# A change to a kernel

A Trainium2 kernel in Tile. Each change is traced through the code before it is run; then its result is given, and at the end why.

## The inputs

From the reference program:

~~~python
D_MODEL = 1024
BATCH = 1
SEQ = 256
DEPTH = 1
MIX_WIDTH = D_MODEL
HEAD_DIM = 64
SWA_Q_HEADS = 8
SWA_KV_HEADS = 2
SWA_GROUP = SWA_Q_HEADS // SWA_KV_HEADS
WINDOW = 128
BLOCK = 128
DIFF_HEADS = 4
DIFF_VDIM = 2 * HEAD_DIM
Q_BLOCK = 128
SWA_Q_COLS = SWA_Q_HEADS * HEAD_DIM
SWA_KV_COLS = SWA_KV_HEADS * HEAD_DIM
DIFF_QK_COLS = DIFF_HEADS * 2 * HEAD_DIM
DIFF_V_COLS = DIFF_HEADS * DIFF_VDIM
IN_COLS = SWA_Q_COLS + 2 * SWA_KV_COLS + 2 * DIFF_QK_COLS + DIFF_V_COLS
SWA_OUT = SWA_Q_HEADS * HEAD_DIM
DIFF_OUT = DIFF_HEADS * DIFF_VDIM
MEM_LEN = 256
CROSS_HEADS = 4
CROSS_HEAD_DIM = D_MODEL // CROSS_HEADS
D_FF = 4 * D_MODEL
ROPE_THETA = 10000.0
NORM_EPS = 1e-5
DEPTH_2 = 2
D_FF_2 = 2816
N_EVEN = (DEPTH_2 + 1) // 2
N_ODD = DEPTH_2 // 2
N_ADA = 9
EPS = 1e-6
NEG_INF = -1e30
CONV_WIDTH = 512
CONV_GROUPS = 8
CONV_TAPS = 3
MLA_HEADS = 8
MLA_NOPE = 64
MLA_ROPE = 32
MLA_V = 64
Q_LORA = 256
KV_LORA = 128
HY_IN = 3 * CONV_WIDTH + Q_LORA + KV_LORA + MLA_ROPE
def setup_inputs(seed=0):
    out = dict(first_inputs(seed))
    for name, value in second_inputs(seed + 1).items():
        if name != "x":
            out[name + "_2"] = value
    return out
def setup_inputs(seed=0):
    import zlib
    import numpy as np
    out = dict(_drawn_inputs(seed))
    spreads = {}
    factors = {'g_mix': 3.006,
     'sinks': 7.919,
     'lambda_q1': 3.711,
     'lambda_k2': 8.0,
     'g_diff': 4.324,
     'g_cross': 8.0,
     'g_mem': 8.0,
     'g_mlp': 3.185,
     'g_final': 2.747,
     'norm_g_2': 5.022,
     'final_g_2': 8.43,
     'hy_q_norm_2': 60.353,
     'hy_kv_norm_2': 64.0,
     'nsa_cmp_pe_2': 57.976,
     'nsa_gate_b_2': 64.0,
     'nsa_cmp_w1_2': 3.115}
    for name, (base, spread) in spreads.items():
        noise = np.random.default_rng([zlib.crc32(name.encode()), seed]).standard_normal(out[name].shape)
        drawn = base * np.exp(spread * noise) if base else spread * noise
        out[name] = __import__('jax').numpy.asarray(drawn.astype(out[name].dtype))
    for name, factor in factors.items():
        out[name] = (out[name] * factor).astype(out[name].dtype)
    return out
~~~

## The kernel

This version passes the check below. Parts that the changes do not touch are left out, as marked.

~~~python
import math
from collections import deque
from contextlib import ExitStack
import numpy as np
import concourse.bass as bass
import concourse.tile as tile
from concourse import mybir
import concourse._compat as _compat
def _warn_once_fixed(msg, *args, **kwargs):
    pass
_compat.warn_once_per_call_stack = _warn_once_fixed
_compat.log.warn_once_per_call_stack = _warn_once_fixed
F = mybir.dt.float32
R = mybir.dt.float32r
B16 = mybir.dt.bfloat16
I32 = mybir.dt.int32
AF = mybir.ActivationFunctionType
OP = mybir.AluOpType
AX = mybir.AxisListType
P = 128
S = 256
D = 1024
KD = D // P
DFF1 = 4096
DFF2 = 2816
NEG = -1e30
# ... lines 27 to 32 stand in the diff
def _units(seq):
    T, _, n = seq.shape
    per = 2048 // n
    assert T % per == 0
    u = seq.reshape(T // per, per, P, n).transpose(0, 2, 1, 3)
    return np.ascontiguousarray(u).reshape(T // per, P, per * n)
def pack_pairs(w):
    t = _tiles(w)
    K, M = t.shape[:2]
# ... lines 42 to 46 left out
def pack_rows(w, kk):
    K, M = w.shape
# ... lines 49 to 90 left out
    parts = [w[:, 1536:1920], z(64), w[:, 1920:1952], z(32)]
# ... lines 92 to 113 left out
    col = [cols(g("c_2")[0])]
# ... lines 115 to 125 left out
    row = np.concatenate([g("sinks")[0], g("lambda_q1")[0], g("lambda_k1")[0],
                          g("lambda_q2")[0], g("lambda_k2")[0], g("nsa_gate_b_2")[0]])
# ... lines 128 to 130 left out
def constants():
    p = np.arange(P)
    eye = np.eye(P, dtype=np.float32)
# ... lines 134 to 159 left out
    parts = [eye, perm64, permM, kz,
# ... lines 161 to 165 left out
        self.at, o = {}, 0
# ... lines 167 to 170 left out
COLP = Slices([("c", 8), ("g_mix", 8), ("g_cross", 8), ("g_mem", 8), ("g_mlp", 8), ("g_final", 8),
               ("final_g", 8), ("norm_g", 48), ("ada_b", 144), ("conv", 12), ("q_norm", 2),
               ("kv_norm", 1), ("g_diff", 1), ("pe", 32), ("w2k", 128), ("w2v", 128)])
ROWP = Slices([("sinks", 8), ("lq1", 64), ("lk1", 64), ("lq2", 64), ("lk2", 64), ("gate_b", 48)])
CST = Slices([("eye", 128), ("perm64", 128), ("permM", 128), ("kz", 32),
# ... lines 176 to 182 stand in the diff
        if j >= len(b) or (i < len(a) and i * len(b) <= j * len(a)):
# ... lines 184 to 189 left out
class Kernel:
    def __init__(self, tc, ctx, dram, out):
        self.tc, self.nc, self.dram, self.out = tc, tc.nc, dram, out
# ... lines 193 to 200 left out
    def g(self, name, dt=F, shape=None):
        return self.gp.tile(shape or [P, S], dt, name=name, tag="g")
    def w(self, name, shape, dt=F, tag=None, bufs=2):
        return self.work.tile(shape, dt, name=name, tag=tag or name, bufs=bufs)
    def t(self, name, shape=None, dt=F):
        return self.work.tile(shape or [P, S], dt, name=name, tag="t", bufs=9)
    def c(self, name, shape, dt=F):
        return self.const.tile(shape, dt, name=name, tag=name)
    def ps(self, name, shape, tag, bufs=2, dt=F):
        return self.psum.tile(shape, dt, name=name, tag=tag, bufs=bufs)
    def act(self, out, in_, func=AF.Copy, **k):
        return self.nc.scalar.activation(out, in_, func, **k)
# ... lines 213 to 218 left out
    def split(self, hi, lo, src):
        self.act(hi, src)
        self.nc.vector.tensor_tensor(lo, src, hi.bitcast(F), OP.subtract)
    def mm(self, out, lhsT, rhs, start=True, stop=True):
        self.nc.tensor.matmul(out, lhsT, rhs, start=start, stop=stop, skip_group_check=True)
    def mm3(self, out, w, x, start, stop, swap=False):
# ... lines 225 to 227 left out
            prod = [(xh, wh), (xh, wl), (xl, wh)]
# ... lines 229 to 295 stand in the diff
        total = npairs * kc * 2
        for s0 in range(0, total, sub_tiles):
            def fn(hi, lo, s0=s0):
                for t in range(s0, s0 + sub_tiles):
# ... lines 300 to 302 left out
                        state["ps"] = self.ps("mm", [P, 2, S], "mm")
# ... lines 304 to 312 left out
    def singles(self, name, x, kc, evac, nm=8):
        steps, state = [], {}
        for s0 in range(0, nm * kc, 8):
# ... lines 316 to 319 left out
                        state["ps"] = self.ps("mm", [P, S], "mm")
# ... lines 321 to 328 left out
    def rowsteps(self, name, x, width, evac, unit0=0, nk=8, kk=4, sub_k=2):
        steps, state = [], {}
        for k0 in range(0, nk, sub_k):
            def fn(hi, lo, k0=k0):
                if k0 == 0:
                    state["ps"] = [self.ps("mm", [P, 512], "mm") for _ in range(2)]
                for k in range(k0, k0 + sub_k):
                    o = (k - k0) * width
                    for tb in range(2):
                        t = slice(tb * P, tb * P + P)
                        self.mm3(state["ps"][tb][:, :width], (hi[:, o:o + width], lo[:, o:o + width]),
                                 (x[0](k)[:, t], x[1](k)[:, t]), start=k == 0, stop=k == nk - 1, swap=True)
                if k0 + sub_k == nk:
                    for tb in range(2):
                        evac(tb, state["ps"][tb])
# ... lines 344 to 412 stand in the diff
        return steps
    def h_alloc(self):
        hi = self.work.tile([P, KD, S], R, name="hhi", tag="hhi", bufs=1)
        lo = self.work.tile([P, KD, S], R, name="hlo", tag="hlo", bufs=1)
        self.h = (hi, lo)
    def h_dst(self):
        def dst(c):
            if c == 0:
                self.h_alloc()
            return self.h[0][:, c, :], self.h[1][:, c, :]
        return dst
    def h_src(self):
        return (lambda k: self.h[0][:, k, :], lambda k: self.h[1][:, k, :])
    def take(self, n):
        out = []
        while self.fill and (n > 0 or self.fill[0].unit is None):
            s = self.fill.popleft()
            out.append(s)
            if s.unit is not None:
                n -= 1
        return out
    def take_all(self, r):
        out = []
        while self.fill and self.fill[0].tag <= r:
            out.append(self.fill.popleft())
        return out
    def ada_steps(self, l):
        st = {}
        steps = []
        M = self.M[l]
        def unit(u):
            def fn(raw):
                if u == 0:
# ... lines 446 to 457 stand in the diff
                sb = self.w("adasb", [P, 512], tag="big", bufs=1)
                self.act(sb, st["ps"])
# ... lines 460 to 467 stand in the diff
                        self.nc.vector.tensor_add(
                            M[:, s, 4 * jh:4 * jh + 4], tp[:, :, 32 * g + r],
                            self.ada_b[:, l, s, 4 * jh:4 * jh + 4])
                for s in (2 * r, 2 * r + 1):
# ... lines 472 to 475 left out
                    elif s in (2, 8):
                        self.nc.vector.tensor_scalar(M[:, s, :], M[:, s, :], 0.5, None, op0=OP.mult)
            return fn
        for u in range(36):
            s = Step(unit(u), (f"ada{l}", u), raw=True)
            s.tag = 10 * l + min(u // 8, 4)
            steps.append(s)
# ... lines 483 to 488 stand in the diff
        ps = self.ps("sc", [P, 3, P], tag)
        if mask == "caus":
            self.mm(ps[:, 0:3:2, :], self.identb, self.mask[:, 0:3:2, :], start=True, stop=False)
        else:
            self.mm(ps, self.identb, self.mask, start=True, stop=False)
        self.mm(ps[:, 0, :], q[:, :P], kz[:, :P], start=False, stop=True)
        self.mm(ps[:, 1:3, :], q[:, P:], kz, start=False, stop=True)
        return ps
    def softmax(self, ps, sink=None, factor=None):
# ... lines 498 to 522 left out
        ps = self.ps("pT", [P, 3, P], "T")
# ... lines 524 to 531 left out
    def rope(self, ps, C, Sn, perm, scale):
        raw = self.t("ra")
        self.act(raw, ps)
        def fin(outs):
# ... lines 536 to 545 left out
    def split_out(self, ps, name, scale=None):
        hi, lo = self.g(name + "h", R), self.g(name + "l", R)
# ... lines 548 to 557 left out
        return t
# ... lines 559 to 569 stand in the diff
        self.kzm, self.cadd, self.cmul = k("kz"), k("cadd"), k("cmul")
        self.inv, self.sgn = k("inv"), k("sgn")
        self.norm_g = self.col("norm_g").rearrange("p (l s c) -> p l s c", l=2, s=3)
        self.ada_b = self.col("ada_b").rearrange("p (l s c) -> p l s c", l=2, s=9)
        self.mods = [self.c(f"M{l}", [P, 9, 8]) for l in range(2)]
        self.ones = self.c("ones", [P, P])
        nc.vector.memset(self.ones, 1.0)
        self.eps = {}
        for e in (1e-5, 1e-6):
# ... lines 579 to 606 stand in the diff
        two_pi = 2 * math.pi
# ... lines 608 to 614 left out
        for n in range(2):
            pos = self.t("posf")
# ... lines 617 to 628 left out
            self.act(kf, ang, AF.Abs)
# ... lines 630 to 635 stand in the diff
        d = self.w("lam", [P, 2], bufs=1)
        for n in range(2):
            t = self.w("lamt", [P, 64], bufs=1)
            nc.vector.tensor_mul(t, self.row(f"lq{n + 1}"), self.row(f"lk{n + 1}"))
            nc.vector.tensor_reduce(d[:, n:n + 1], t, AX.X, OP.add)
        self.act(d, d, AF.Exp)
        self.lam = self.c("lamc", [P, 1])
        nc.vector.tensor_sub(self.lam, d[:, 0:1], d[:, 1:2])
# ... lines 644 to 654 stand in the diff
        def mdst(c):
# ... lines 656 to 663 stand in the diff
        C = lambda: self.tab[0]
# ... lines 665 to 674 left out
        def fin_in(pr):
            def fn():
                al = slice(0, P)
                if pr == 0:
                    kz[0], kz[1] = self.zeroed("kz0", 0), self.zeroed("kz1", 1)
                    pend.pop((0, 0))([(slice(0, 64), kz[0]), (slice(64, P), kz[1])])
                    tp = self.ps("vaT", [P, 2, P], "T")
# ... lines 682 to 701 left out
        ins = self.pairs("w_in", h, KD, evac_in, npairs=7)
# ... lines 703 to 716 left out
        def sS(hd):
            def fn():
                j, kv = hd % 4, hd // 4
                ps = self.scores(qr[j], kz[kv], mask="swa")
                p, r = self.softmax(ps, sink=hd)
                self.scale_p(p, r)
                sw[hd] = p
            return Step(fn)
        def sT(hd):
            def fn():
                sw[hd] = self.transp(sw[hd])
            return Step(fn)
        def sP(hd, j, kv):
            def fn():
                if kv == 0:
                    sw["o"] = self.ps("o", [P, S], "O", bufs=1)
                v = lambda tb: va[0][:, tb * P + 64 * kv:tb * P + 64 * kv + 64]
                self.pv(sw["o"][64 * kv:64 * kv + 64, :], v(0), v(1), sw.pop(hd))
                if kv == 1:
                    o[j] = self.split_out(sw["o"], "o")
# ... lines 737 to 749 stand in the diff
        steps += msteps
        steps += merge(seq[cut:], att)
# ... lines 752 to 768 left out
            def fn():
                df[hd] = self.transp(df[hd])
# ... lines 771 to 800 left out
            def fn():
                tp = self.ps("odT", [P, 2, P], "T")
                od = dall["o"][hd]
                for tb in range(2):
                    nc.tensor.transpose(tp[:, tb, :], od[:, tb * P:tb * P + P], self.eye)
                o[4 + hd] = self.split_out(tp.rearrange("p a b -> p (a b)"), "o", scale=self.gd)
# ... lines 807 to 824 left out
        def evac_cv(half):
            def fn(tb, ps):
                for n in range(2):
                    t = cv[tb, 2 * half + n] = self.g("cv")
                    self.copy(t, ps[:, n * S:(n + 1) * S])
            return fn
        csteps = self.pairs("w_ck", hms, KD, evac_ck, npairs=4)
# ... lines 832 to 851 stand in the diff
                t = cq[2 * pr + m] = self.g("cq")
                self.act(t, ps[:, m, :], AF.Copy, scale=1.0 / 16)
        cqs = self.pairs("w_cq", h, KD, evac_cq, npairs=4)
# ... lines 855 to 870 left out
        def xT(hd):
            def fn():
                tp = self.ps("pT", [P, 2, S], "T")
# ... lines 874 to 882 left out
            def fn():
                t = xa.pop(hd)
                for dc in range(2):
                    ps = self.ps("o", [P, S], "O", bufs=1)
                    for n in range(2):
                        self.mm(ps, cv[n, hd][:, dc * P:dc * P + P], t[n], start=n == 0, stop=n == 1)
                    o[2 * hd + dc] = self.split_out(ps, "o")
            return Step(fn)
        xatt = []
        for n in range(4 + 2):
            if n < 4:
                xatt += [xS(n, 0), xS(n, 1)]
            if 1 <= n < 5:
                xatt += [xT(n - 1)]
            if 2 <= n:
                xatt += [xP(n - 2)]
# ... lines 899 to 906 stand in the diff
                t = self.t("ft")
# ... lines 908 to 910 left out
                self.split(gh, gl, t)
                gg[2 * pr + m] = (gh, gl)
# ... lines 913 to 942 stand in the diff
            self.act(s, ps[:, 0, :], AF.Silu)
            nc.vector.tensor_mul(s, ps[:, 1, :], s)
            gh, gl = self.g("gh", R), self.g("gl", R)
# ... lines 946 to 959 stand in the diff
        pend, q, kz, v = {}, {}, {}, {}
        tab = lambda: self.tab[1]
        def evac_z(pr, ps):
            for m in range(2):
                i = 2 * pr + m
                src = ps[:, m, :]
                if i < 3:
# ... lines 967 to 975 stand in the diff
                    c, b = divmod(i - 4, 3)
                    if b == 0:
                        t = z["u"] = self.t("cu")
                        self.act(t, src)
                    elif b == 1:
# ... lines 981 to 983 left out
                    else:
# ... lines 985 to 991 left out
                        hi, lo = self.g("yh", R), self.g("yl", R)
                        self.split(hi, lo, a)
                        y[c] = (hi, lo)
        zs = self.pairs("hy_in", h, KD, evac_z, npairs=8)
        def kr_fin():
            t = z["kr"] = self.g("krr")
            pend.pop("kr")([(slice(0, P), t)])
        def qdst(c):
            cqn[c] = (self.g("cqh", R), self.g("cql", R))
            return cqn[c]
# ... lines 1002 to 1013 stand in the diff
                pend[2 * pr + m] = self.rope(ps[:, m, :], *tab(), self.permM, scale)
        def fin_q(pr):
            def fn():
                for m in range(2):
                    t = q[2 * pr + m] = self.g("q")
                    pend.pop(2 * pr + m)([(slice(0, P), t)])
# ... lines 1020 to 1030 left out
                ps = self.ps("mm", [P, 512], "mm")
# ... lines 1032 to 1039 left out
        at, sw = [], {}
        def mS(hd):
            def fn():
                ps = self.scores(q[hd], kz[hd])
                p, r = self.softmax(ps)
                self.scale_p(p, r)
                sw[hd] = p
            return Step(fn)
        def mT(hd):
            def fn():
                sw[hd] = self.transp(sw[hd])
            return Step(fn)
        def mP(hd):
            def fn():
                e = hd % 2
                if e == 0:
                    sw["o"] = self.ps("o", [P, S], "O", bufs=1)
                vv = lambda tb: v[tb][hd // 4][:, (hd % 4) * 64:(hd % 4) * 64 + 64]
                self.pv(sw["o"][64 * e:64 * e + 64, :], vv(0), vv(1), sw.pop(hd))
# ... lines 1059 to 1074 stand in the diff
        out = []
        for n, s in enumerate(ss):
# ... lines 1077 to 1079 left out
    def nsa(self):
# ... lines 1081 to 1088 stand in the diff
        def evac_in(pr, ps):
            if pr == 0:
                for m in range(2):
                    t = kb[m] = [self.g("kb"), self.g("kb")]
                    src = ps[:, m, :]
# ... lines 1094 to 1107 left out
        ins = self.pairs("nsa_in", h, KD, evac_in, npairs=6)
        gate = {}
# ... lines 1110 to 1196 left out
        def cT(half):
            def fn():
                s = cmp.pop(("p", half))
                tp = self.ps("cT", [P, 2, P], "T")
                for tb in range(2):
                    nc.tensor.transpose(tp[:, tb, :], s[:, tb].rearrange("p j n -> p (j n)"), self.eye)
                t = cmp["pT", half] = self.g("cpT")
                self.copy(t, tp.rearrange("p a b -> p (a b)"))
            return Step(fn)
        sw = {}
        def nS(j, g, b):
            def fn():
                ps = self.scores(q[j], kz[b, g])
                gv = gate["g"].rearrange("p t (h b) -> p t h b", b=3)
                p, r = self.softmax(ps, factor=gv[:, :, 8 * g + j, 1 + b])
                self.scale_p(p, r)
                sw[j, g, b] = p
            return Step(fn)
        def nT(j, g, b):
            def fn():
                sw[j, g, b] = self.transp(sw[j, g, b])
            return Step(fn)
        def nP(j, g, b):
            def fn():
                if g == 0 and b == 0:
                    ps = sw["o"] = self.ps("o", [P, S], "O", bufs=1)
                    self.mm(ps, cmp["v"][j % 4 // 2][:, j % 2, :], cmp["pT", j // 4], start=True, stop=False)
                v = lambda tb: vt[tb][:, b * P + 64 * g:b * P + 64 * g + 64]
                self.pv(sw["o"][64 * g:64 * g + 64, :], v(0), v(1), sw.pop((j, g, b)), start=False, stop=b == 1)
                if g == 1 and b == 1:
                    o[j] = self.split_out(sw["o"], "o")
# ... lines 1228 to 1287 stand in the diff
    def __getitem__(self, i):
        return self.k.mods[self.l][i]
def emit(tc, dram, out):
    with ExitStack() as ctx:
        k = Kernel(tc, ctx, dram, out)
        ctx.enter_context(tc.manual_schedule())
        k.build()
def kernel(**inputs):
# ... lines 1296 to 1299 left out
    dram = {}
    for n, a in arrays.items():
        dram[n] = nc.dram_tensor(n, a.shape, mybir.dt.from_np(a.dtype), kind="ExternalInput").ap()
# ... lines 1303 to 1308 left out
~~~

## The check

Each version is built for the chip and then run in the instruction-level simulator with its race detector on. The run must end, and the outputs must be finite and agree with the reference within bounds. A version can fail by a data race, a semaphore race, a deadlock, NaN or inf, wrong values, a read of memory that it has not written, or a refusal by the build. The simulator fills memory that was never written with NaN and refuses most reads of bytes that still belong to an earlier tile. Tile gives a tile its slot at its first write; tiles of one tag take their slots in the order in which the code first writes them, while other ready work may be reordered; a deadlock over slots is found when the kernel is built.

## Change 1, to the kernel above

~~~diff
--- before.py
+++ after.py
@@ -27,6 +27,7 @@
 RAW_BUFS = 5
 SPLIT_BUFS = 5
 SPLIT_AHEAD = 3
+LEAD = 2
 def _tiles(w):
     K, M = w.shape
     return w.reshape(K // P, P, M // P, P).transpose(0, 2, 1, 3)
@@ -176,7 +177,7 @@
               ("cadd", 32), ("cmul", 32), ("inv", 2), ("sgn", 2)])
 class Step:
     def __init__(self, fn, unit=None, sub=None, raw=False):
-        self.fn, self.unit, self.sub, self.raw = fn, unit, sub, raw
+        self.fn, self.unit, self.sub, self.raw, self.late = fn, unit, sub, raw, 0
 def merge(a, b):
     out, i, j = [], 0, 0
     while i < len(a) or j < len(b):
@@ -229,67 +230,67 @@
         for n, (l, r) in enumerate(prod):
             self.mm(out, l, r, start=start and n == 0, stop=stop and n == 2)
     def stream_init(self, steps):
-        self.order, seen = [], None
+        entries, seen, nreg = [], None, 0
         for s in steps:
             if s.unit is not None and s.unit != seen:
-                self.order.append((s.unit, s.raw, []))
+                entries.append([(nreg + LEAD, 0) if s.raw else (nreg, 1), s.unit, s.raw, []])
+                nreg += not s.raw
                 seen = s.unit
             if s.sub is not None:
-                self.order[-1][2].append(s.sub)
+                entries[-1][3].append(s.sub)
+        self.order = sorted(range(len(entries)), key=lambda e: entries[e][0])
+        self.entries = entries
         self.live, self.raws, self.next_dma = 0, {}, 0
-        self.subs = [(u, n, len(o[2])) for u, o in enumerate(self.order) for n in range(len(o[2]))]
-        self.next_split, self.cur = 0, -1
+        self.subs = [(e, n, len(x[3])) for e, x in enumerate(entries) for n in range(len(x[3]))]
+        self.next_split = 0
         self.parts = {}
-    def issue(self):
-        while self.live < RAW_BUFS and self.next_dma < len(self.order):
-            (name, idx), raw, subs = self.order[self.next_dma]
+    def issue(self, upto=RAW_BUFS):
+        while self.live < upto and self.next_dma < len(self.order):
+            e = self.order[self.next_dma]
+            name, idx = self.entries[e][1]
             src = self.dram[name]
             n = src.shape[-1]
             t = self.rawp.tile([P, 2048], F, name="raw", tag="raw")
-            self.nc.sync.dma_start(t[:, :n], src[idx] if len(src.shape) == 3 else src)
-            self.raws[self.next_dma] = t
+            self.nc.sync.dma_start(t[:, :n], src[idx])
+            self.raws[e] = t
             self.next_dma += 1
             self.live += 1
     def pump(self, must):
-        upto = must + SPLIT_AHEAD
-        while self.next_split <= upto and self.next_split < len(self.subs):
-            u, n, cnt = self.subs[self.next_split]
+        while self.next_split <= must + SPLIT_AHEAD and self.next_split < len(self.subs):
+            e, n, cnt = self.subs[self.next_split]
             self.issue()
-            if u >= self.next_dma:
+            if e not in self.raws:
                 assert self.next_split > must
                 break
-            a, b = self.order[u][2][n]
-            src = self.raws[u][:, a:b]
+            a, b = self.entries[e][3][n]
             hi = self.hp.tile([P, 1024], R, name="whi", tag="whi")
             lo = self.hp.tile([P, 1024], R, name="wlo", tag="wlo")
-            self.split(hi[:, :b - a], lo[:, :b - a], src)
+            self.split(hi[:, :b - a], lo[:, :b - a], self.raws[e][:, a:b])
             self.parts[self.next_split] = (hi, lo)
             if n == cnt - 1:
-                del self.raws[u]
+                del self.raws[e]
                 self.live -= 1
             self.next_split += 1
             self.issue()
     def run(self, steps):
         self.stream_init(steps)
-        self.issue()
-        u, seen, s_i = -1, None, -1
+        e, seen, s_i = -1, None, -1
         for s in steps:
             if s.unit is not None and s.unit != seen:
-                u += 1
+                e += 1
                 seen = s.unit
             if s.raw:
                 self.issue()
-                s.fn(self.raws.pop(u))
+                s.fn(self.raws.pop(e))
                 self.live -= 1
                 self.issue()
             elif s.sub is not None:
                 s_i += 1
                 self.pump(s_i)
-                hi, lo = self.parts.pop(s_i)
-                s.fn(hi, lo)
+                s.fn(*self.parts.pop(s_i))
             else:
                 s.fn()
-        assert u == len(self.order) - 1
+        assert e == len(self.entries) - 1
     def pairs(self, name, x, kc, evac, unit0=0, npairs=None):
         steps, state = [], {}
         sub_tiles = 8
@@ -344,69 +345,105 @@
             u, r = divmod(k0, kk)
             steps.append(Step(fn, (name, unit0 + u), (r * width, (r + sub_k) * width)))
         return steps
-    def norm_part(self, st, c, n, xc):
-        sq = self.t("sq")
-        self.act(sq, xc, AF.Square)
-        if n == 1:
-            st["last"] = sq
-        elif c == 0:
-            st["acc"] = sq
-        elif c < n - 1:
-            acc = self.t("acc")
-            self.nc.vector.tensor_add(acc, st["acc"], sq)
-            st["acc"] = acc
-        else:
-            st["last"] = sq
+    def norm_part(self, st, c, n, xc, gain):
+        nc = self.nc
+        if c == max(0, n - 3):
+            nc.scalar.preload_act_table(AF.Sqrt)
+        gains = st.get("two")
+        for key in ("", "2") if gains else ("",):
+            sq = self.t("sq")
+            if key:
+                self.act(sq, xc, AF.Square, scale=gains(c))
+            else:
+                self.act(sq, xc, AF.Square)
+            if c == n - 1:
+                st["last" + key] = sq
+            elif c == 0:
+                st["acc" + key] = sq
+            else:
+                acc = self.t("acc")
+                nc.vector.tensor_add(acc, st["acc" + key], sq)
+                st["acc" + key] = acc
+        if gains:
+            return
+        xg = self.g("xg")
+        nc.gpsimd.tensor_scalar(xg, xc, gain(c), None, op0=OP.mult)
+        st.setdefault("xg", []).append(xg)
     def norm_sum(self, st, width, eps):
         nc = self.nc
-        nc.scalar.preload_act_table(AF.Sqrt)
-        ps = self.ps("ssum", [P, 2], "O", bufs=1)
-        src = [x for x in (st.get("acc"), st["last"]) if x is not None]
-        first = True
-        for n, sq in enumerate(src):
+        two = "two" in st
+        ps = self.ps("ssum", [P, 4], "O", bufs=1)
+        order = [(k, o) for k in ("acc", "last") for o in ((0, 1) if two else (0,))
+                 if k + ("2" if o else "") in st]
+        for n, (k, o) in enumerate(order):
+            sq = st[k + ("2" if o else "")]
             for tb in range(2):
-                self.mm(ps[:, tb:tb + 1], sq[:, tb * P:tb * P + P], self.ones[:, :1], start=first,
-                        stop=n == len(src) - 1)
-                first = False
-        sd = self.w("sd", [P, 2])
-        self.act(sd, ps, AF.Sqrt, scale=1.0 / width, bias=self.eps[eps])
-        rr = self.w("rr", [P, 2])
-        nc.vector.reciprocal(rr, sd)
-        dg = self.t("dg")
-        for tb in range(2):
-            nc.vector.tensor_scalar(dg[:, tb * P:tb * P + P], self.eye, rr[:, tb:tb + 1], None, op0=OP.mult)
-        st["dg"] = dg
-        return st
+                self.mm(ps[:, 2 * o + tb:2 * o + tb + 1], sq[:, tb * P:tb * P + P], self.ones[:, :1],
+                        start=n == 0 and tb == 0, stop=k == "last")
+        def inverse(src, e, name):
+            sd = self.w("sd", [P, 2])
+            self.act(sd, src, AF.Sqrt, scale=1.0 / width, bias=self.eps[e])
+            rr = self.w(name, [P, 2])
+            nc.vector.reciprocal(rr, sd)
+            return rr
+        def diag(rr):
+            dg = self.t("dg")
+            for tb in range(2):
+                nc.vector.tensor_scalar(dg[:, tb * P:tb * P + P], self.eye, rr[:, tb:tb + 1], None, op0=OP.mult)
+            return dg
+        rr = inverse(ps[:, 0:2], eps, "rr")
+        if two:
+            v = self.w("v2", [P, 2])
+            nc.vector.tensor_mul(v, rr, rr)
+            nc.vector.tensor_tensor(v, ps[:, 2:4], v, OP.mult)
+            r2 = inverse(v, 1e-6, "rr2")
+            nc.vector.tensor_mul(r2, r2, rr)
+            st["dg"] = diag(r2)
+            st["dg1"] = diag(rr)
+        else:
+            st["dg"] = diag(rr)
     def norm_bc(self, st):
         rb = self.ps("rb", [P, S], "S")
         self.mm(rb, self.ones, st["dg"])
         st["rb"] = rb
-    def norm_apply(self, st, c, xc, gain, shift, hi, lo):
+    def norm_apply(self, st, n, shift, dst):
         nc = self.nc
-        t = self.t("nt")
-        nc.vector.scalar_tensor_tensor(t, xc, gain, st["rb"], op0=OP.mult, op1=OP.mult)
-        if shift is None:
-            self.split(hi, lo, t)
-        else:
-            self.act(hi, t, AF.Identity, bias=shift)
-            nc.vector.scalar_tensor_tensor(lo, t, shift, hi.bitcast(F), op0=OP.add, op1=OP.subtract)
-    def norm_steps(self, st, x, n, width, eps, gain, shift, dst, fill=(1, 1, 1), part=False, table=None):
+        lo_of = []
+        for c in range(n):
+            t = self.t("nt")
+            if "two" in st:
+                nc.vector.scalar_tensor_tensor(t, self.x[:, c, :], st["gain"](c), st["rb"],
+                                               op0=OP.mult, op1=OP.mult)
+            else:
+                nc.vector.tensor_tensor(t, st["xg"][c], st["rb"], OP.mult)
+            hi, lo = dst(c)
+            if shift is None:
+                self.act(hi, t)
+                lo_of.append((nc.vector.tensor_tensor, (lo, t, hi.bitcast(F), OP.subtract), {}))
+            else:
+                sh = shift(c)
+                self.act(hi, t, AF.Identity, bias=sh)
+                lo_of.append((nc.vector.scalar_tensor_tensor, (lo, t, sh, hi.bitcast(F)),
+                              dict(op0=OP.add, op1=OP.subtract)))
+            if c:
+                f, a, k = lo_of[c - 1]
+                f(*a, **k)
+        f, a, k = lo_of[-1]
+        f(*a, **k)
+    def norm_steps(self, st, n, width, eps, shift, dst, fill=(1, 1, 1), part=None, table=None, after=None):
         steps = []
         if part:
-            def f0():
-                for c in range(n):
-                    self.norm_part(st, c, n, x(c))
-            steps.append(Step(f0))
+            steps.append(Step(part))
         steps += self.take(fill[0])
         steps.append(Step(lambda: self.norm_sum(st, width, eps)))
         steps += self.take(fill[1])
         def f2():
             self.norm_bc(st)
+            self.norm_apply(st, n, shift, dst)
             if table is not None:
                 self.nc.scalar.preload_act_table(table)
-            for c in range(n):
-                hi, lo = dst(c)
-                self.norm_apply(st, c, x(c), gain(c), shift(c) if shift else None, hi, lo)
+            if after is not None:
+                after()
             st.clear()
         steps.append(Step(f2))
         steps += self.take(fill[2])
@@ -446,12 +483,14 @@
                     st["ps"] = self.ps("ada", [P, 512], "ada", bufs=1)
                 for b in range(4):
                     if u < 32:
-                        r, k, g = u // 8, u % 8, b
-                    else:
-                        r, k, g = 4, 2 * (u - 32) + b // 2, b % 2
-                    self.mm(st["ps"][32 * g:32 * g + 32, :], self.Z[:, k, 31 - r:63 - r],
-                            raw[:, b * 512:(b + 1) * 512], start=u == 0,
-                            stop=u == (35 if g < 2 else 31))
+                        r, k, w = u // 8, u % 8, 512
+                        self.mm(st["ps"][32 * b:32 * b + 32, :], self.Z[:, k, 31 - r:63 - r],
+                                raw[:, b * 512:(b + 1) * 512], start=u == 0, stop=u == 31)
+                        continue
+                    for kk in range(2):
+                        k = 2 * (u - 32) + kk
+                        self.mm(st["ps"][32 * b:32 * b + 32, :256], self.Z[:, k, 27:59],
+                                raw[:, kk * 1024 + b * 256:kk * 1024 + (b + 1) * 256], start=False, stop=u == 35)
             return fn
         def post(r):
             def fn():
@@ -460,8 +499,12 @@
                 tp = self.ps("adat", [P, 4, P], "T")
                 for c in range(4):
                     self.nc.tensor.transpose(tp[:, c, :], sb[:, c * P:(c + 1) * P], self.eye)
+                if r == 4:
+                    for g in range(4):
+                        self.nc.vector.tensor_add(M[:, 8, 2 * g:2 * g + 2], tp[:, 0:2, 32 * g + 4],
+                                                  self.ada_b[:, l, 8, 2 * g:2 * g + 2])
                 for s in (2 * r, 2 * r + 1):
-                    if s > 8:
+                    if s >= 8:
                         continue
                     for jh in range(2):
                         g = (2 * s + jh) % 4
@@ -483,6 +526,7 @@
             if u % 8 == 7 or u == 35:
                 s = Step(post(min(u // 8, 4)))
                 s.tag = 10 * l + min(u // 8, 4)
+                s.late = 2
                 steps.append(s)
         return steps
     def scores(self, q, kz, tag="S", mask="caus"):
@@ -559,11 +603,15 @@
     def load_consts(self):
         nc = self.nc
         colp = self.c("colp", [P, COLP.size])
-        nc.sync.dma_start(colp, self.dram["colp"])
         cst = self.c("cst", [P, CST.size])
+        self.x = self.c("x", [P, KD, S])
+        for c in range(0, KD, 2):
+            nc.sync.dma_start(self.x[:, c:c + 2, :], self.dram["xT"][:, c:c + 2, :])
+            if c == 0:
+                nc.sync.dma_start(colp, self.dram["colp"])
         nc.sync.dma_start(cst, self.dram["cst"])
-        self.x = self.c("x", [P, KD, S])
-        nc.sync.dma_start(self.x, self.dram["xT"])
+        self.issue(1)
+        self.late_loads()
         self.col = lambda n: colp[:, COLP.at[n][0]:COLP.at[n][1]]
         k = lambda n: cst[:, CST.at[n][0]:CST.at[n][1]]
         self.eye, self.perm64, self.permM = k("eye"), k("perm64"), k("permM")
@@ -579,28 +627,33 @@
             t = self.c(f"eps{e}", [P, 1])
             nc.vector.memset(t, e)
             self.eps[e] = t
-        self.Z = self.c("Z", [P, 8, 63])
-        nc.gpsimd.memset(self.Z, 0.0)
-        self.act(self.Z[:, :, 31], self.col("c"), AF.Silu)
-        self.identb = self.c("identb", [P, P], B16)
-        nc.vector.tensor_copy(self.identb, self.eye)
-    def late_consts(self):
+    def late_loads(self):
         nc = self.nc
         rowp = self.c("rowp", [P, ROWP.size])
+        self.posi = self.w("posi", [P, 2, S], I32, tag="big", bufs=1)
+        nc.sync.dma_start(self.posi, self.dram["pos"])
         nc.sync.dma_start(rowp, self.dram["rowp"])
         self.row = lambda n: rowp[:, ROWP.at[n][0]:ROWP.at[n][1]]
-        self.posi = self.w("posi", [P, 2, S], I32, tag="big", bufs=1)
-        nc.sync.dma_start(self.posi, self.dram["pos"])
-        mv = self.c("maskvz", [P, 7, P], B16)
-        mvf = mv.rearrange("p a b -> p (a b)")
+        self.issue(2)
+        self.mtmp = []
         for n, e in ((0, 384), (384, 640), (640, 896)):
             t = self.w("mtmp", [P, 384], tag="p", bufs=4)
             nc.sync.dma_start(t[:, :e - n], self.dram["cstb"][:, n:e])
-            nc.gpsimd.tensor_copy(mvf[:, n:e], t[:, :e - n])
-        self.mask, self.vzm = mv[:, 0:3, :], mv[:, 3:7, :]
+            self.mtmp.append((t, n, e))
+        self.issue(4)
         self.mem = [self.g(f"mem{c}") for c in range(KD)]
         for c in range(KD):
             nc.sync.dma_start(self.mem[c], self.dram["memT"][:, c, :])
+        self.issue()
+    def late_consts(self):
+        nc = self.nc
+        mv = self.c("maskvz", [P, 7, P], B16)
+        mvf = mv.rearrange("p a b -> p (a b)")
+        for t, n, e in self.mtmp:
+            nc.gpsimd.tensor_copy(mvf[:, n:e], t[:, :e - n])
+        self.mask, self.vzm = mv[:, 0:3, :], mv[:, 3:7, :]
+        self.identb = self.c("identb", [P, P], B16)
+        nc.gpsimd.tensor_copy(self.identb, self.eye)
     def rope_tables(self):
         nc = self.nc
         self.tab = []
@@ -630,6 +683,9 @@
             self.act(cs, kf, AF.Sin, scale=-1.0, bias=hpi)
             nc.vector.tensor_scalar(sn, sn, self.sgn[:, n:n + 1], None, op0=OP.mult)
             self.tab.append((cs, sn))
+        self.Z = self.c("Z", [P, 8, 63])
+        nc.gpsimd.memset(self.Z, 0.0)
+        self.act(self.Z[:, :, 31], self.col("c"), AF.Silu)
         self.sinks = self.row("sinks")
         self.nsinks = self.c("nsinks", [P, 8])
         nc.vector.tensor_scalar(self.nsinks, self.sinks, -1.0, None, op0=OP.mult)
@@ -644,11 +700,15 @@
         nc.vector.tensor_scalar(self.lam, self.lam, 0.8 - 0.6, None, op0=OP.add)
     def first_block(self):
         nc = self.nc
-        steps = [Step(self.load_consts), Step(self.late_consts)]
+        steps = [Step(self.load_consts)]
         st = {}
         xs = lambda c: self.x[:, c, :]
         gcol = lambda n: (lambda c: self.col(n)[:, c:c + 1])
-        steps += self.norm_steps(st, xs, KD, D, 1e-5, gcol("g_mix"), None, self.h_dst(), fill=(5, 1, 1), part=True)
+        def first_part():
+            for c in range(KD):
+                self.norm_part(st, c, KD, xs(c), gcol("g_mix"))
+        steps += self.norm_steps(st, KD, D, 1e-5, None, self.h_dst(), fill=(0, 0, 0), part=first_part)
+        steps.append(Step(self.late_consts))
         steps.append(Step(self.rope_tables))
         h = self.h_src()
         hm = {}
@@ -656,8 +716,10 @@
             hm[c] = (self.g(f"hmh{c}", R), self.g(f"hml{c}", R))
             return hm[c]
         stm = {}
-        msteps = self.norm_steps(stm, lambda c: self.mem[c], KD, D, 1e-5, gcol("g_mem"), None, mdst,
-                                 fill=(0, 0, 0), part=True, table=AF.Exp)
+        def mem_part():
+            for c in range(KD):
+                self.norm_part(stm, c, KD, self.mem[c], gcol("g_mem"))
+        msteps = self.norm_steps(stm, KD, D, 1e-5, None, mdst, fill=(0, 0, 0), part=mem_part, table=AF.Exp)
         hms = (lambda k: hm[k][0], lambda k: hm[k][1])
         qr, kz, va, qd, kd, vd = {}, {}, {}, {}, {}, {}
         pend = {}
@@ -737,13 +799,13 @@
             return Step(fn)
         heads = [(j, kv) for j in range(4) for kv in range(2)]
         att = []
-        for n in range(8 + 3):
+        for n in range(8 + 4):
             if n < 8:
                 att.append(sS(heads[n][0] + 4 * heads[n][1]))
-            if 1 <= n < 9:
-                att.append(sT(heads[n - 1][0] + 4 * heads[n - 1][1]))
-            if 3 <= n:
-                j, kv = heads[n - 3]
+            if 2 <= n < 10:
+                att.append(sT(heads[n - 2][0] + 4 * heads[n - 2][1]))
+            if 4 <= n:
+                j, kv = heads[n - 4]
                 att.append(sP(j + 4 * kv, j, kv))
         cut = 3 * 3
         steps += seq[:cut]
@@ -832,20 +894,19 @@
         for half in range(2):
             csteps += self.rowsteps("w_cv", hms, 512, evac_cv(half), unit0=2 * half)
         steps += merge(csteps, datt)
-        def residual(st, gain=None):
+        def residual(st, gate, gain):
             def evac(m, ps):
                 xc = self.x[:, m, :]
-                if gain is None:
+                if gate is None:
                     nc.vector.tensor_add(xc, ps, xc)
                 else:
-                    nc.vector.scalar_tensor_tensor(xc, ps, gain(m), xc, op0=OP.mult, op1=OP.add)
-                self.norm_part(st, m, KD, xc)
+                    nc.vector.scalar_tensor_tensor(xc, ps, gate(m), xc, op0=OP.mult, op1=OP.add)
+                self.norm_part(st, m, KD, xc, gain)
             return evac
         self.residual = residual
         osrc = (lambda k: o[k][0], lambda k: o[k][1])
-        steps += self.singles("w_out", osrc, KD, residual(st))
-        steps += self.norm_steps(st, xs, KD, D, 1e-5, gcol("g_cross"), None, self.h_dst(), fill=(1, 1, 2),
-                                 table=AF.Exp)
+        steps += self.singles("w_out", osrc, KD, residual(st, None, gcol("g_cross")))
+        steps += self.norm_steps(st, KD, D, 1e-5, None, self.h_dst(), fill=(1, 1, 2), table=AF.Exp)
         cq = {}
         def evac_cq(pr, ps):
             for m in range(2):
@@ -899,8 +960,8 @@
         steps += cqs[:4]
         steps += merge(cqs[4:], xatt[:2])
         steps += merge(xatt[2:], self.take(8))
-        steps += self.singles("w_co", osrc, KD, residual(st))
-        steps += self.norm_steps(st, xs, KD, D, 1e-5, gcol("g_mlp"), None, self.h_dst(), fill=(1, 1, 2))
+        steps += self.singles("w_co", osrc, KD, residual(st, None, gcol("g_mlp")))
+        steps += self.norm_steps(st, KD, D, 1e-5, None, self.h_dst(), fill=(1, 1, 2))
         gg = {}
         def evac_up(pr, ps):
             for m in range(2):
@@ -913,30 +974,35 @@
         gsrc = (lambda k: gg[k][0], lambda k: gg[k][1])
         self.gg, self.gsrc = gg, gsrc
         mlp = self.pairs("w_up", h, KD, evac_up, npairs=16)
-        mlp += self.singles("w_down", gsrc, 32, residual(st))
+        M = self.M[0]
+        def two():
+            st["two"] = gcol("g_final")
+            g2 = self.c("g2", [P, KD])
+            nc.vector.tensor_mul(g2, self.col("g_final"), M[:, 1, :])
+            st["gain"] = lambda c: g2[:, c:c + 1]
         rest = self.take_all(4)
-        steps += merge(mlp[:56], rest) + mlp[56:]
-        steps += self.take(1)
-        steps.append(Step(lambda: self.norm_sum(st, D, 1e-5)))
-        steps += self.take(1)
-        def fin():
-            self.norm_bc(st)
-            rb = st["rb"]
-            st.clear()
+        steps += merge(mlp, rest)
+        steps.append(Step(two))
+        steps += self.singles("w_down", gsrc, 32, residual(st, None, None))
+        self.st = st
+        def keep_x():
+            rb = self.ps("rb1", [P, S], "S")
+            self.mm(rb, self.ones, st["dg1"])
             for c in range(KD):
                 nc.vector.scalar_tensor_tensor(xs(c), xs(c), self.col("g_final")[:, c:c + 1], rb,
                                                op0=OP.mult, op1=OP.mult)
-                self.norm_part(st, c, KD, xs(c))
-        steps.append(Step(fin))
-        self.st = st
+        self.keep_x = keep_x
         return steps
     def ff(self, l, f, fill):
         st, nc = self.st, self.nc
         M = self.M[l]
         s0 = 0 if f == 0 else 6
         xs = lambda c: self.x[:, c, :]
-        steps = self.norm_steps(st, xs, KD, D, 1e-6, lambda c: M[:, s0 + 1, c:c + 1],
-                                lambda c: M[:, s0, c:c + 1], self.h_dst(), fill=fill, table=AF.Silu)
+        first = (l, f) == (0, 0)
+        steps = self.norm_steps(st, KD, D, 1e-5 if first else 1e-6, lambda c: M[:, s0, c:c + 1], self.h_dst(),
+                                fill=fill, table=AF.Silu, after=self.keep_x if first else None)
+        nxt = {(0, 0): lambda c: self.M[0][:, 4, c:c + 1], (0, 1): lambda c: self.M[1][:, 1, c:c + 1],
+               (1, 0): lambda c: self.M[1][:, 4, c:c + 1], (1, 1): lambda c: self.col("final_g")[:, c:c + 1]}[l, f]
         gg = self.gg
         def evac(pr, ps):
             s = self.t("ft")
@@ -946,14 +1012,14 @@
             self.split(gh, gl, s)
             gg[pr] = (gh, gl)
         steps += self.pairs(f"w13_{l}{f}", self.h_src(), KD, evac, npairs=22)
-        steps += self.singles(f"w2_{l}{f}", self.gsrc, 22, self.residual(st, lambda m: M[:, s0 + 2, m:m + 1]))
+        steps += self.singles(f"w2_{l}{f}", self.gsrc, 22, self.residual(st, lambda m: M[:, s0 + 2, m:m + 1], nxt))
         return steps
     def hybrid(self):
         st, nc = self.st, self.nc
         M = self.M[0]
         xs = lambda c: self.x[:, c, :]
-        steps = self.norm_steps(st, xs, KD, D, 1e-6, lambda c: M[:, 4, c:c + 1], lambda c: M[:, 3, c:c + 1],
-                                self.h_dst(), fill=(1, 1, 2), table=AF.Exp)
+        steps = self.norm_steps(st, KD, D, 1e-6, lambda c: M[:, 3, c:c + 1], self.h_dst(), fill=(1, 1, 2),
+                                table=AF.Exp)
         h = self.h_src()
         z, y, cqn, ckvn = {}, {}, {}, {}
         stq, stk = {}, {}
@@ -967,9 +1033,9 @@
                     t = z[i] = self.g("z")
                     self.act(t, src)
                     if i < 2:
-                        self.norm_part(stq, i, 2, t)
+                        self.norm_part(stq, i, 2, t, lambda c: self.col("q_norm")[:, c:c + 1])
                     else:
-                        self.norm_part(stk, 0, 1, t)
+                        self.norm_part(stk, 0, 1, t, lambda c: self.col("kv_norm"))
                 elif i == 3:
                     pend["kr"] = self.rope(src, *tab(), self.permM, 1.0)
                 else:
@@ -1002,12 +1068,10 @@
         def kdst(c):
             ckvn[c] = (self.g("ckh", R), self.g("ckl", R))
             return ckvn[c]
-        nq = self.norm_steps(stq, lambda c: z[c], 2, 256, 1e-6, lambda c: self.col("q_norm")[:, c:c + 1], None,
-                             qdst, fill=(0, 0, 0))
-        nk = self.norm_steps(stk, lambda c: z[2], 1, 128, 1e-6, lambda c: self.col("kv_norm")[:, c:c + 1], None,
-                             kdst, fill=(0, 0, 0), table=AF.Exp)
+        nq = self.norm_steps(stq, 2, 256, 1e-6, None, qdst, fill=(0, 0, 0))
+        nk = self.norm_steps(stk, 1, 128, 1e-6, None, kdst, fill=(0, 0, 0), table=AF.Exp)
         steps += zs[:4]
-        steps += zs[4:5] + [nq[0], nk[0], Step(kr_fin)] + zs[5:6] + [nq[1], nk[1]]
+        steps += zs[4:5] + [nq[0], nk[0], Step(kr_fin)] + zs[5:6] + [nq[1], nk[1]] + self.take(2)
         scale = 96 ** -0.5
         def evac_q(pr, ps):
             for m in range(2):
@@ -1059,16 +1123,16 @@
                 if e == 1:
                     y[4 + hd // 2] = self.split_out(sw["o"], "o")
             return Step(fn)
-        for n in range(8 + 3):
+        for n in range(8 + 4):
             if n < 8:
                 at.append(mS(n))
-            if 1 <= n < 9:
-                at.append(mT(n - 1))
-            if 3 <= n:
-                at.append(mP(n - 3))
-        steps += merge(at, zs[8:])
+            if 2 <= n < 10:
+                at.append(mT(n - 2))
+            if 4 <= n:
+                at.append(mP(n - 4))
+        steps += merge(at, merge(zs[8:], self.take(6)))
         ysrc = (lambda k: y[k][0], lambda k: y[k][1])
-        steps += self.singles("hy_out", ysrc, KD, self.residual(st, lambda m: M[:, 5, m:m + 1]))
+        steps += self.singles("hy_out", ysrc, KD, self.residual(st, lambda m: M[:, 5, m:m + 1], lambda c: M[:, 7, c:c + 1]))
         return steps
     def uq_steps(self, qsrc, evac_q, fin_q):
         ss = self.pairs("hy_uq", qsrc, 2, evac_q, npairs=4)
@@ -1081,8 +1145,8 @@
         st, nc = self.st, self.nc
         M = self.M[1]
         xs = lambda c: self.x[:, c, :]
-        steps = self.norm_steps(st, xs, KD, D, 1e-6, lambda c: M[:, 4, c:c + 1], lambda c: M[:, 3, c:c + 1],
-                                self.h_dst(), fill=(1, 1, 2), table=AF.Silu)
+        steps = self.norm_steps(st, KD, D, 1e-6, lambda c: M[:, 3, c:c + 1], self.h_dst(), fill=(1, 1, 2),
+                                table=AF.Silu)
         h = self.h_src()
         kb, kz, q, vt, o = {}, {}, {}, {}, {}
         cmp = {}
@@ -1228,60 +1292,65 @@
             return Step(fn)
         items = [(j, g, b) for j in range(8) for b in range(2) for g in range(2)]
         att = []
-        for n in range(len(items) + 3):
+        for n in range(len(items) + 4):
+            if n == len(items) // 2:
+                half = len(att)
             if n < len(items):
                 att.append(nS(*items[n]))
-            if 1 <= n < len(items) + 1:
-                att.append(nT(*items[n - 1]))
-            if n == 1:
-                att.append(cS(0))
-            if n == 2:
-                att.append(cT(0))
-            if n == 17:
-                att.append(cS(1))
-            if n == 18:
-                att.append(cT(1))
-            if 3 <= n:
-                att.append(nP(*items[n - 3]))
+            if 2 <= n < len(items) + 2:
+                att.append(nT(*items[n - 2]))
+            if n in (1, 17):
+                att.append(cS(n // 17))
+            if n in (3, 19):
+                att.append(cT(n // 17))
+            if 4 <= n:
+                att.append(nP(*items[n - 4]))
         steps += ins[:2] + [cmp1(0), cmp1(1)] + ins[2:4] + [cmp2(0), cmp2(1)] + vs
         steps += [Step(lambda: nc.scalar.preload_act_table(AF.Exp))]
         steps += ins[4:8]
-        steps += merge(ins[8:12], att[:34]) + merge(att[34:], self.take_all(13))
+        steps += merge(ins[8:12], att[:half]) + merge(att[half:], self.take_all(13))
         osrc = (lambda k: o[k][0], lambda k: o[k][1])
-        steps += self.singles("nsa_out", osrc, KD, self.residual(st, lambda m: M[:, 5, m:m + 1]))
+        steps += self.singles("nsa_out", osrc, KD, self.residual(st, lambda m: M[:, 5, m:m + 1], lambda c: M[:, 7, c:c + 1]))
         return steps
     def finish(self):
         st, nc = self.st, self.nc
         steps = [Step(lambda: self.norm_sum(st, D, 1e-6))]
         def fn():
             self.norm_bc(st)
-            for c in range(KD):
-                t = self.g("y")
-                nc.vector.scalar_tensor_tensor(t, self.x[:, c, :], self.col("final_g")[:, c:c + 1], st["rb"],
-                                               op0=OP.mult, op1=OP.mult)
-                nc.sync.dma_start(self.out[:, c, :], t)
+            for c in range(0, KD, 2):
+                for n in (c, c + 1):
+                    nc.vector.tensor_tensor(self.x[:, n, :], st["xg"][n], st["rb"], OP.mult)
+                nc.sync.dma_start(self.out[:, c:c + 2, :], self.x[:, c:c + 2, :])
         steps.append(Step(fn))
         return steps
     def build(self):
-        self.M = [None, None]
-        a0 = lambda: self.ada_steps(0)
+        self.M = [LazyM(self, 0), LazyM(self, 1)]
         self.fill = deque()
-        self.M = [LazyM(self, 0), LazyM(self, 1)]
         for l in range(2):
             self.fill.extend(self.ada_steps(l))
         steps = self.first_block()
-        steps += self.ff(0, 0, (2, 2, 3))
+        steps += self.ff(0, 0, (1, 1, 2))
         steps += self.hybrid()
         steps += self.ff(0, 1, (1, 1, 2))
-        rest = self.take_all(12)
-        n = len(steps)
-        steps = steps[:n - 60] + merge(steps[n - 60:n - 8], rest) + steps[n - 8:]
-        steps += self.ff(1, 0, (1, 1, 1))
+        steps += self.ff(1, 0, (1, 1, 2))
         steps += self.nsa()
         steps += self.ff(1, 1, (1, 1, 2))
-        steps += self.take(100)
+        assert not self.fill
         steps += self.finish()
-        self.run(steps)
+        self.run(postpone(steps))
+def postpone(steps):
+    out, held = [], []
+    for s in steps:
+        if s.late:
+            held.append([s.late, s])
+            continue
+        out.append(s)
+        if s.sub is not None:
+            for h in held:
+                h[0] -= 1
+            out += [h[1] for h in held if h[0] == 0]
+            held = [h for h in held if h[0] > 0]
+    return out + [h[1] for h in held]
 class LazyM:
     def __init__(self, k, l):
         self.k, self.l = k, l
~~~

### Trace

1. The diff in order.
 - `LEAD = 2`; `Step.late`; `merge` itself unchanged.
 - `stream_init`, `issue`, `pump`, `run`: DMA order sorted apart from use order; pool tags `raw`, `whi`, `wlo`.
 - `norm_part`, `norm_sum`, `norm_apply`, `norm_steps`: gain applied early into `xg` on GpSimd; `ssum` is now [P,4]; a `two` form joins two norms; `lo` lags by one chunk.
 - `ada_steps`: units 32 to 35 spread over four quadrants; `post` for r = 4 changed; `late = 2` on `post`.
 - `load_consts`, `late_loads`, `late_consts`, `rope_tables`: loads moved; `Z` and `identb` moved.
 - First block, `ff`, `hybrid`, `nsa`: new gains for the next norm; transposes and PV one trip later; new fill counts.
 - `finish` writes in place into `x`; `build` calls `postpone(steps)`.

2. Raw streaming. Entry e gets key (nreg+2, 0) if raw, else (nreg, 1). Raw entries therefore come before split entry nreg+2 and after entry nreg+1. Can a needed raw be missing while five are live? Split-ahead loads may sit before it, but `pump` frees an entry at its last sub. At a raw step with nreg = r, entries up to r-1 are used. The live ones ahead of it are at most splits r and r+1 plus earlier raws, normally within five. `take(2)` and the fills put at most a few raws together, `take(8)` eight, each popped in order. No stall appears.

3. Ada arithmetic. For u = 32, kk = 0, k = 0: `Z[:, k, 27:59]` has its column 31 at position 4, so row 32b+4 receives columns b*256 onward. Other rows gain zero. `start=False` on bits set by u = 0..31 accumulates. Row 4 was touched with zeros before, so it starts from 0. Chunks 2b and 2b+1 land in `tp[:, 0:2, 32 * g + 4]`, written to `M[:, 8, 2g:2g+2]`. The second loop over s is separate and still holds the 0.5 factor for s = 8. This part agrees.

4. `ssum`: the first matmul alone has `start`. The Trainium skill's PSUM page says that `first_mm` clears the bits of the bank and that later writes overwrite where a bit is clear. Columns 1 to 3 are thus first overwritten, then added to. The order acc, acc2, last, last2 is sound.

5. GpSimd operands of the `xg` multiply: `xc` is `self.x`, a memory tile or a `z` tile, and the gain is a column of `colp` or M. All are in SBUF, so the PSUM bar on GpSimd is not met. In `two`, the second variance is `ps[:, 2:4]` times rr squared, over width, plus 1e-6: the mean square of the normed x. `keep_x` applies `dg1` after `norm_apply` read the old x. This closes.

6. Load order: `Z` is written in `rope_tables`, and `first_part` precedes it with fill (0,0,0), so no ada unit reads `Z` early. `identb` is written in `late_consts`, before any `scores`.

7. `postpone`. A step with `late = 2` is held until two steps with `s.sub is not None` have passed. Ada units are `Step(unit(u), ..., raw=True)` with sub None, and attention steps are `Step(fn)` with sub None; neither counts. Which reader of M follows closely after a `post`?

8. Layer 0: `take_all(4)` takes all that is left of it, merged with `mlp`, followed by `two` and the `w_down` subs. `two` reads M[1], from r = 0, written long before. M[2] to M[8] are read later; post(4) appears after two subs at most, and layer 1's `ada` tile with bufs=1 is first written only after all of `w_down`. The one slot is free by then.

9. Layer 1 unit counts: `ff(0,0)` takes 1+1+2 = 4; `hybrid` 4+2+6 = 12, total 16; `ff(0,1)` 20; `ff(1,0)` 24; the `nsa` norm 28. `take_all(13)` then gives u = 28..31 and post(3). Four units, 32..35, remain for `ff(1,1)` with (1,1,2), which agrees with `assert not self.fill`.

10. Readers in layer 1: `ff(0,1)` residual reads M[1] (post(0), done in `hybrid`). `ff(1,0)` residual reads gate M[2] and gain M[4]: post(2) follows u = 23 in the third fill of its norm, is held for two `w13_10` subs, and comes well before `w2_10`. Good.

11. `nsa`: `steps += merge(ins[8:12], att[:half]) + merge(att[half:], self.take_all(13))`. The second list has five elements from the fill, post(3) last, and otherwise only attention steps. After post(3) is held, no sub remains in that merge. The next subs are those of `singles("nsa_out", osrc, KD, ...)`.

12. `singles` with kc = 8 walks `range(0, nm * kc, 8)`: eight subs, eight k-tiles each, one `mm` tile of [P,S] per m. Sub 0 completes m = 0; the evacuating lines are left out, yet eight tiles per sub finish one m each. `postpone` emits sub 0 (held count 2 to 1), sub 1 (1 to 0), and only then post(3).

13. Evacuation m = 0 runs `residual(...)`, whose new tail is `self.norm_part(st, m, KD, xc, gain)` with gain `lambda c: M[:, 7, c:c + 1]`. There `nc.gpsimd.tensor_scalar(xg, xc, gain(c), None, op0=OP.mult)` reads `mods[1][:, 7, 0:1]`. Who writes s = 7? s in (2r, 2r+1) gives r = 3, hence post(3) alone. No printed line fills `mods` with a memset. At m = 0 and m = 1 the bytes are unwritten; Tile orders by program order, so the later write cannot serve the earlier read.

14. Layer 0's equal in `hybrid` reads M[0][7], written during `mlp`; no fault. In the old code, M[7] was read only in the following `ff`, so the gap is new. Remaining places: `finish` stores x after its multiply, tracked by Tile; attention lag 4 keeps heads in code order, though the slot count of tag `p` at 4 is tight: head n+2's p is written with n+1's and n+2's live, and transposed outputs go elsewhere on left-out lines.

15. Weighing: the slot questions stay possible at most. The read of M[1][7] before post(3) is certain on every schedule, since it is fixed by the emission order. Its bytes were never written and hold the simulator's NaN. The forecast names the unwritten read as the first failure.

Verdict before the run: it reads memory that it has not written, or goes out of bounds (chance of passing: 6 in 100).

### Result

The version read memory that it had not written, or went out of bounds.

~~~text
RuntimeError: Attempt to read data for sbuf tensor M1_121 (id: 28) accessed memory that's uninitialized
~~~

## Trying a fix

Steps 11 to 13 found this: `M1_121` is the layer 1 tile of `self.mods`, read at s = 7 before the held post(3). The repair must emit that post ahead of `nsa_out`. Exempting only (1, 31) from `late` leaves every other post held.

~~~diff
--- before.py
+++ after.py
@@ -527,5 +527,5 @@
                 s = Step(post(min(u // 8, 4)))
                 s.tag = 10 * l + min(u // 8, 4)
-                s.late = 2
+                s.late = 0 if (l, u) == (1, 31) else 2
                 steps.append(s)
         return steps
~~~

With `late` at 0, post(3) of layer 1 stays inside the merge with attention, where the earlier kernel also had it, so s = 6 and 7 are written before the first `nsa_out` sub. It takes the `big` and `T` slots amid attention. Other readers of M follow their posts by many subs. The residual risk is a later fault in `ff(1, 1)` or `finish`, or wrong values that the NaN read hid; both look sound in the printed code. Chance of passing: 85 in 100.

The patched version passed the check.

The run confirms that emitting post(3) of layer 1 inside the attention merge removes the unwritten read, with no later failure in this check; the patched version was not run on a chip. The patch cures the fault. It gives up the two-sub hold for that one post. The counting in `postpone`, which ignores attention steps, is another place to mend.

## Why change 1 failed

The deciding rule is that a writer must be emitted before its reader. Tile orders accesses by the order in which the code emits them, so a later write cannot serve an earlier read. The rule rests on the code, and the runs bear it out.

Before the change, row 7 was read only in the following `ff`, and post(3) was not held, so both protections went at once.

A chip would be harmed: nothing writes those bytes beforehand, so chunks 0 and 1 of `xg` would be scaled by stale SBUF contents.

The trace in hindsight. The forecast before the first run was right, and steps 7 and 9 to 13 decided it. Their counts hold on recount: 4 + 12 + 4 + 4 + 4 = 28 units precede `take_all(13)`. The second half of the attention list has 56 steps; post(3) enters the merge after 45 of them, so 11 follow it and none has a sub.

One remark in step 14 is wrong: `sT(n)` is emitted after `sS(n + 2)`, so head n+2's p is written with the p tiles of n and n+1 live, not those of n+1 and n+2. The verdict did not rest on it. Step 2 rested on a guess ("normally within five"), and step 14's remark on tag `p` rested on the left-out lines of `softmax`. Step 12 inferred one evacuation per sub across left-out lines of `singles`.

The first result settles that the build finished and that the run stopped at a read of layer 1's M. The patched version leaves the raw streaming and the attention lag of 4 unchanged, so those doubts did not fail the check there.

To carry over. When a change moves a read earlier (here a norm's gain into the previous residual) and also delays the writer by a count of certain steps, walk the emitted order at each reader and check whether the stretch before it, from where the writer is held, contains as many steps that the count recognises as the hold asks for.
